# A change to a kernel

A Trainium2 kernel in Tile. Each change is traced through the code before it is run; then its result is given, and at the end why.

## The inputs

From the reference program:

~~~python
D_MODEL = 1024
BATCH = 1
SEQ = 256
DEPTH = 1
CHUNK = 64
N_MEM = 256
N_BRANCH = 4
MIX_W = D_MODEL // 2
CONV_WIDTH = 31
GLA_H = 4
GLA_DK = MIX_W // (2 * GLA_H)
GLA_DV = MIX_W // GLA_H
GLA_LOWRANK = 16
GLA_TAU = 16.0
SB_DH = 64
SB_H = MIX_W // SB_DH
SB_BLOCK = 128
LRU_BLOCKS = 8
LRU_BW = MIX_W // LRU_BLOCKS
LRU_CONV = 4
LRU_C = 8.0
MEM_H = 4
MEM_DH = D_MODEL // MEM_H
N_EXPERTS = 32
TOP_K = 4
MOE_FF = D_MODEL
SWIGLU_LIMIT = 7.0
SWIGLU_ALPHA = 1.702
MOE_BLOCK = 128
LN_EPS = 1e-5
DEEPNORM_ALPHA = (2 * DEPTH) ** 0.25
DEEPNORM_BETA = (8 * DEPTH) ** -0.25
IN_SIZES = (MIX_W, MIX_W,
            GLA_H * GLA_DK, GLA_H * GLA_DK, GLA_H * GLA_DV, GLA_H * GLA_DV, GLA_LOWRANK,
            SB_H * SB_DH, SB_H * SB_DH, SB_H * SB_DH,
            MIX_W, MIX_W,
            N_BRANCH * D_MODEL)
IN_COLS = sum(IN_SIZES)
SPLIT_POINTS = tuple(int(v) for v in np.cumsum(IN_SIZES)[:-1])
kernel_name = "hybrid_streaming_encoder_deepnorm_moe"
~~~

The reference program's inputs, by name, type and shape:

~~~text
x: float32 [1, 256, 1024]
mem: float32 [1, 256, 1024]
ln0_g: float32 [1024]
ln0_b: float32 [1024]
w_in: float32 [1, 1024, 9232]
b_in: float32 [1, 9232]
conv_a_w: float32 [1, 31, 512]
conv_a_b: float32 [1, 512]
ln_a_g: float32 [1, 512]
ln_a_b: float32 [1, 512]
gla_wa2: float32 [1, 16, 256]
gla_ba: float32 [1, 256]
gla_norm_g: float32 [1, 128]
conv_d_w: float32 [1, 4, 512]
conv_d_b: float32 [1, 512]
lru_wa: float32 [1, 8, 64, 64]
lru_ba: float32 [1, 512]
lru_wx: float32 [1, 8, 64, 64]
lru_bx: float32 [1, 512]
lru_lambda: float32 [1, 512]
w_branch: float32 [1, 4, 512, 1024]
w_out: float32 [1, 1024, 1024]
b_out: float32 [1, 1024]
ln1_g: float32 [1, 1024]
ln1_b: float32 [1, 1024]
ca_wq: float32 [1, 1024, 1024]
ca_wk: float32 [1, 1024, 1024]
ca_wv: float32 [1, 1024, 1024]
ca_wo: float32 [1, 1024, 1024]
ln2_g: float32 [1, 1024]
ln2_b: float32 [1, 1024]
router_w: float32 [1, 1024, 32]
router_b: float32 [1, 32]
moe_w1: float32 [1, 32, 1024, 2048]
moe_b1: float32 [1, 32, 2048]
moe_w2: float32 [1, 32, 1024, 1024]
moe_b2: float32 [1, 32, 1024]
ln3_g: float32 [1, 1024]
ln3_b: float32 [1, 1024]
~~~

## The kernel

This version passes the check below. Parts that the changes do not touch are left out, as marked.

~~~python
from contextlib import ExitStack
import concourse.bass as bass
import concourse.tile as tile
from concourse import mybir
from concourse._compat import with_exitstack
F32 = mybir.dt.float32
F32R = mybir.dt.float32r
BF16 = mybir.dt.bfloat16
I32 = mybir.dt.int32
AF = mybir.ActivationFunctionType
ALU = mybir.AluOpType
AX = mybir.AxisListType
ET = mybir.EngineType
PSUM = bass.MemoryType.PSUM
P = 128
D = 1024
T = 256
# ... lines 18 to 26 stand in the diff
LIMIT = 7.0
NEG = -1.0e30
BIG = 1024.0
_COLS = {}
_n = 0
for _name, _w in (("b0", 20), ("b1", 52), ("blr", 1), ("ln0g", 8), ("ln0b", 8), ("caw", 124), ("cab", 4),
                  ("lnag", 4), ("lnab", 4), ("gba", 2), ("gng", 1), ("cdw", 16), ("cdb", 4), ("lba", 4),
                  ("lbx", 4), ("lam", 4), ("ln1g", 8), ("ln1b", 8), ("ln2g", 8), ("ln2b", 8)):
    _COLS[_name] = _n
    _n += _w
NCOL = _n
@with_exitstack
def hybrid_layer_kernel(ctx: ExitStack, tc: tile.TileContext, t, dbg=None):
    nc = tc.nc
    V, A, G, PE, S = nc.vector, nc.scalar, nc.gpsimd, nc.tensor, nc.sync
    ctx.enter_context(tc.manual_schedule())
    def dump(name, ap):
        if dbg and name in dbg:
            S.dma_start(dbg[name], ap)
    xrow = t["x"].rearrange("b (n p) d -> p (b n) d", p=P)
    cp = ctx.enter_context(tc.tile_pool(name="consts", bufs=1))
    slots = {}
    def open_ring(names, **kw):
        pool = ctx.enter_context(tc.tile_pool(name="ring_" + names[0], bufs=1, reuse_waits="tile", **kw))
        slots.update((n, pool) for n in names)
    def slot(where, shape, name, dt=F32):
        return slots[where].tile(shape, dt, tag=where, name=name)
# ... lines 54 to 56 left out
    pax = pre.enter_context(tc.tile_pool(name="pax", bufs=2, space=PSUM, reuse_waits="tile"))
# ... lines 58 to 63 left out
    xt = [xp.tile([P, D], F32, tag="xt", bufs=2, name=f"xt{i}") for i in range(NT)]
    for i in range(NT):
        S.dma_start(xt[i], xrow[:, i, :])
    cols = cp.tile([P, NCOL], F32, name="cols")
    def col(name, j=0, rows=P):
        o = _COLS[name] + j
        return cols[:rows, o:o + 1]
    def bias_col(c):
        return col("b0", c // P) if c < 2560 else col("b1", (c - 2576) // P)
    ident = cp.tile([P, P], F32, name="ident")
    G.memset(ident, 0.0)
    G.affine_select(out=ident, in_=ident, compare_op=ALU.not_equal, fill=1.0, base=0, pattern=[[-1, P]],
                    channel_multiplier=1)
    eps = cp.tile([P, 1], F32, name="eps")
    G.memset(eps, EPS)
    def aggr(pool, st, tag):
        mv = pool.tile([P, 2], F32, tag=tag + "mv", name=tag + "mv", bufs=2)
        V.bn_aggr(mv, st)
        rstd = pool.tile([P, 1], F32, tag=tag + "rs", name=tag + "rs", bufs=2)
        A.activation(rstd, mv[:, 1:2], AF.Sqrt, bias=eps)
# ... lines 84 to 87 left out
    def split(src, hi, lo):
        A.copy(hi, src)
        V.tensor_tensor(lo, src, hi.bitcast(F32), ALU.subtract)
    def mm3(out, wa, xa, ks, first=True, last=True):
        (wh, wl), (xh, xl) = wa, xa
        for i in ks:
            PE.matmul(out, wh(i), xh(i), start=first and i == ks[0], stop=False)
        for i in ks:
            PE.matmul(out, wh(i), xl(i), start=False, stop=False)
        for i in ks:
            PE.matmul(out, wl(i), xh(i), start=False, stop=last and i == ks[-1])
    class Unit:
# ... lines 100 to 102 left out
        def load(self):
            where = "m" if self.i == 2 else f"raw{(self.i - (self.i > 2)) % 2}"
            self.raw = slot(where, [P, self.k * self.c], "w_f")
            S.dma_start(self.raw, self.src)
        def split(self):
            hi = slot(f"hi{self.i % 3}", [P, self.k * self.c], "w_hi", F32R)
            lo = slot(f"lo{self.i % 3}", [P, self.k * self.c], "w_lo", F32R)
            n = self.k * self.c * POOL_PART // 16
            if self.i == 0:
                A.copy(hi[:, :D], self.raw[:, :D])
                V.tensor_copy(hi[:, D:], self.raw[:, D:])
                n = 2 * D
            else:
                A.copy(hi, self.raw)
            if n:
                G.tensor_tensor(lo[:, :n], self.raw[:, :n], hi.bitcast(F32)[:, :n], ALU.subtract)
# ... lines 119 to 123 left out
    def advance():
        for c in sorted(chains, key=lambda c: c is conv[0]):
            if c is conv[0] and heavy:
                heavy.pop()
                continue
            try:
                next(c)
# ... lines 131 to 136 left out
    def prime(nl, ns):
# ... lines 138 to 140 left out
        while st_["split"] < min(ns, len(queue)):
            queue[st_["split"]].split()
            st_["split"] += 1
    def step(n=1):
        for _ in range(n):
# ... lines 146 to 150 left out
            next(r)
            advance()
            for _ in r:
                pass
            st_["done"] += 1
    def cm(ps, j, w, x, k, off=0):
        sl = slice(off + j * P, off + (j + 1) * P)
        mm3(ps[:, j, :], (lambda i: w[0][:, i, sl], lambda i: w[1][:, i, sl]),
            (lambda i: x[0][:, i, :], lambda i: x[1][:, i, :]), range(k))
    def tm(ps, n, w, x, k):
        sl = slice(n * P, (n + 1) * P)
# ... lines 162 to 168 left out
    def to_cm(xn, n, dst, g, b, alloc=None):
        for q in range(2):
            ps = alloc() if alloc else pax.tile([P, 4, P], F32, tag="ax", name="ps_tr")
            for j in range(4):
                k = 4 * q + j
                PE.transpose(ps[:, j, :], xn[:, k * P:(k + 1) * P], ident)
            for j in range(4):
                k = 4 * q + j
                o = dst[:, k, n * P:(n + 1) * P]
                if q:
                    V.tensor_scalar(o, ps[:, j, :], col(g, k), col(b, k), ALU.mult, ALU.add)
                else:
                    A.activation(o, ps[:, j, :], AF.Identity, bias=col(b, k), scale=col(g, k))
# ... lines 182 to 185 left out
    def unit_in(q, f, token_major=False):
# ... lines 187 to 193 left out
        queue.append(Unit(wi[q], KD, 256, run))
# ... lines 195 to 197 left out
    held = {}
# ... lines 199 to 202 left out
    def eva_g(q):
        def f(ps):
            sg = ttile(ap, 512, "a_sg").rearrange("p (b t) -> p b t", b=2)
            for j in range(2):
                c = 2 * q + j
                A.activation(sg[:, j, :], ps[:, j, :], AF.Sigmoid, bias=bias_col(512 + c * P))
                V.scalar_tensor_tensor(u[:, c, 30:286], held["v", q][:, j, :], bias_col(c * P), sg[:, j, :], ALU.add, ALU.mult)
        return f
    def ttile(pool, n, tag, bufs=None, dt=F32):
# ... lines 212 to 250 left out
    G.affine_select(out=ntri, in_=nones, compare_op=ALU.is_ge, fill=0.0, base=0, pattern=[[-1, P]],
                    channel_multiplier=1)
# ... lines 253 to 256 left out
    for j in (0, 2):
        G.affine_select(out=zmask[:, j, :], in_=zmask[:, j, :], compare_op=ALU.is_gt, fill=NEG, base=0,
                        pattern=[[1, P]], channel_multiplier=-1)
    cmaskf = bp.tile([P, P], F32, name="cmaskf")
    G.memset(cmaskf, 1.0)
    G.affine_select(out=cmaskf, in_=cmaskf, compare_op=ALU.is_ge, fill=0.0, base=0, pattern=[[1, P]],
                    channel_multiplier=-1)
# ... lines 264 to 303 left out
    def chain_a():
        sq = b4(ttile(ap, 4 * T, "u", dt=F32))
        ps_m = pax.tile([P, T], F32, tag="ax", name="ps_am")
# ... lines 307 to 312 left out
        ps_m = pax.tile([P, T], F32, tag="ax", name="ps_av")
        for c in range(4):
            PE.matmul(ps_m, ones, sq[:, c, :], start=c == 0, stop=c == 3)
        rs = ttile(ap, T, "a_rs")
# ... lines 317 to 350 left out
    def chain_c():
# ... lines 352 to 354 left out
        for hp in range(5):
            args, sps = [], []
            if hp < 4:
                for par in range(2):
                    rows = slice(par * 64, par * 64 + 64)
# ... lines 360 to 369 left out
            ws = []
# ... lines 371 to 389 left out
                ps = pax.tile([P, T], F32, tag="ax", name="ps_yc")
# ... lines 391 to 410 left out
        ps_l = pax.tile([16, T], F32, tag="ax", name="ps_lr")
# ... lines 412 to 416 left out
        ps_x = pax.tile([P, 2, T], F32, tag="ax", name="ps_ga")
# ... lines 418 to 423 left out
        A.activation(e2, e2, AF.Exp, scale=-1.0)
        A.activation(e2, e2, AF.Ln, bias=1.0)
# ... lines 426 to 431 left out
        A.activation(e1, b16, AF.Exp, scale=1.0 / 16.0)
        A.activation(e2, b16, AF.Exp, scale=-1.0 / 16.0)
        A.activation(e3, e3, AF.Exp, scale=1.0 / 16.0)
# ... lines 435 to 457 left out
    def chain_b():
# ... lines 459 to 462 left out
        for par in range(2):
            ps = pax.tile([P, 4, P], F32, tag="ax", name="ps_st")
            rows = slice(par * 64, (par + 1) * 64)
# ... lines 466 to 475 left out
        ps = pax.tile([P, 4, P], F32, tag="ax", name="ps_ke")
# ... lines 477 to 484 left out
        for c in range(3):
            ps = pax.tile([P, 2, P], F32, tag="ax", name="ps_kv")
            n, rows = c // 2, slice((c % 2) * 64, (c % 2) * 64 + 64)
# ... lines 488 to 498 left out
        for n in range(NT):
            for par in range(2):
                hr = slice(par * 64, par * 64 + 64)
                ps = pax.tile([P, 2, P], F32, tag="ax", name="ps_o")
                for j in range(2):
                    h = 2 * j + par
                    PE.matmul(ps[:, j, :], st[:, n, h, :], vb[:, n, h * P:(h + 1) * P], start=True, stop=False,
                              skip_group_check=True)
# ... lines 507 to 560 left out
    def chain_d():
# ... lines 562 to 571 left out
        A.activation(l_e, l_e, AF.Exp, scale=-1.0)
# ... lines 573 to 591 left out
        for m in range(2):
            for q in range(2):
                ps = psum()
                for j in range(2):
                    c = 2 * q + j
                    for par in range(2):
                        rows = slice(par * 64, (par + 1) * 64)
                        PE.matmul(ps[rows, j, :], lru[rows, m, c, :], xc[rows, c, :], start=True, stop=True,
                                  skip_group_check=True)
# ... lines 601 to 616 left out
        A.activation(th, th, AF.Sqrt, scale=-1.0)
# ... lines 618 to 642 left out
            g = ap.tile([P, 2, T], F32, tag="gate", name="gate", bufs=4)
# ... lines 644 to 647 left out
    def unit_wb(n, hf, first):
# ... lines 649 to 663 left out
        queue.append(Unit(t["w_branch"][2 * n + hf], 4, 512, run))
# ... lines 665 to 679 left out
    for i, n in enumerate((2, 1, 3, 0)):
# ... lines 681 to 696 left out
    chains.append(chain_b0())
# ... lines 698 to 700 left out
    chains.append(conv[0])
    until(7)
    chains.append(chain_c())
    until(16)
    chains.append(chain_d())
    until(18)
    sil_ready.append(1)
    merged = slot("m", [P, KD, T], "merged")
# ... lines 709 to 717 left out
    assert not chains, chains
# ... lines 719 to 722 left out
    p3 = small.enter_context(tc.tile_pool(name="p3", bufs=1, side="right", reuse_waits="tile"))
    def bcast(name):
        o = p3.tile([P, D], F32, tag="bcast", name="bc_" + name, bufs=4)
        S.dma_start(o, t[name].rearrange("(o d) -> o d", o=1).to_broadcast([P, D]))
        return o
    mf = slot("f", [P, KD, T], "memT_f")
    mTh, mTl = (slot(x, [P, KD, T], "memT_" + x, F32R) for x in ("x0", "x1"))
    mx = (mTh, mTl)
    h = slot("h", [P, NT, D], "h")
    st1 = [p3.tile([P, 4, 6], F32, tag="st", bufs=4, name=f"st1{n}") for n in range(NT)]
    def chain_mem():
        S.dma_start(mf, t["memT"])
        S.dma_start(h, xrow)
        g0, b0, bo = bcast("ln0_g"), bcast("ln0_b"), bcast("b_out")
        for q in range(4):
            yield
            yield
            sl = slice(2 * q, 2 * q + 2)
            split(mf[:, sl, :], mTh[:, sl, :], mTl[:, sl, :])
            if q < 2:
                V.tensor_scalar(h[:, q, :], h[:, q, :], *mr0[q], ALU.subtract, ALU.mult)
                G.tensor_tensor(h[:, q, :], h[:, q, :], g0, ALU.mult)
            else:
                G.tensor_tensor(h[:, q - 2, :], h[:, q - 2, :], b0, ALU.add)
        yield
        for n in range(NT):
            yield
            V.scalar_tensor_tensor(h[:, n, :], h[:, n, :], ALPHA, bo, ALU.mult, ALU.add)
    def unit_k(q):
        def run(w):
# ... lines 753 to 756 left out
            A.copy(kT[:, 2 * q:2 * q + 2, :], ps)
        queue.append(Unit(t["ca_wk"][q], KD, 256, run))
    def unit_out(q):
        def run(w):
            sl = slice(q * 256, (q + 1) * 256)
# ... lines 762 to 765 left out
            for n in range(NT):
                V.tensor_tensor(h[:, n, sl], h[:, n, sl], ps[:, n, :], ALU.add)
                V.bn_stats(st1[n][:, q, :], h[:, n, sl])
        queue.append(Unit(t["w_out"][q], KD, 256, run))
    def unit_q(q):
        def run(w):
# ... lines 772 to 775 left out
            A.activation(qT[:, 2 * q:2 * q + 2, :], ps, AF.Copy, scale=0.0625)
            chains.append(chain_att(q))
        queue.append(Unit(t["ca_wq"][q], KD, 256, run))
    def unit_v(q):
        def run(w):
# ... lines 781 to 785 left out
            v_done.append(q)
        queue.append(Unit(t["ca_wv"][q], KD, 256, run))
    def half(ps, n, w, ks, first, last):
        sl = slice(n * P, (n + 1) * P)
        mm3(ps, (lambda i: oT[0][:, i, sl], lambda i: oT[1][:, i, sl]),
            (lambda i: w[0][:, i, :], lambda i: w[1][:, i, :]), ks, first, last)
    def eva_o(q, n, ps):
        sl = slice(q * 256, (q + 1) * 256)
        V.scalar_tensor_tensor(h[:, n, sl], h[:, n, sl], ALPHA, ps, ALU.mult, ALU.add)
        V.bn_stats(st2[n][:, q, :], h[:, n, sl])
    def unit_o(q):
        def run(w):
            ps = [psum()[:, 0, :] for _ in range(NT)]
# ... lines 799 to 805 left out
            elif q == 1:
# ... lines 807 to 811 left out
            elif q == 2:
                w2 = (w, queue[st_["done"] + 1].w)
                pss = (ps, [psum()[:, 0, :] for _ in range(NT)])
                for n in range(NT):
                    for i in range(2):
                        half(pss[i][n], n, w2[i], range(8), True, True)
                        eva_o(2 + i, n, pss[i][n])
# ... lines 819 to 825 left out
        queue.append(Unit(t["ca_wo"][q], KD, 256, run))
    unit_k(0)
    for q in range(4):
        unit_out(q)
    for q in range(1, 4):
        unit_k(q)
    for q in range(4):
        unit_q(q)
    for q in range(4):
        unit_v(q)
    for q in range(4):
        unit_o(q)
    chains.append(chain_a())
    chains.append(chain_mem())
    until(NMIX)
    assert not chains, chains
    dump("merged", merged)
    br.close()
    open_ring(["k", "v", "ah", "al", "e1", "e2", "b"])
    rt = ctx.enter_context(tc.tile_pool(name="routing", bufs=1, reuse_waits="tile"))
    merged_x = (slot("ah", [P, KD, T], "merged_hi", F32R), slot("al", [P, KD, T], "merged_lo", F32R))
    for q in range(4):
        sl = slice(2 * q, 2 * q + 2)
        split(merged[:, sl, :], merged_x[0][:, sl, :], merged_x[1][:, sl, :])
# ... lines 850 to 877 stand in the diff
    b1f = slot("e1", [96, 2 * D], "b1f")
# ... lines 879 to 889 stand in the diff
        G.memset(tri, 1.0)
# ... lines 891 to 904 stand in the diff
        yield
        for rows in (96, 64, 32):
            for q in range(2):
                yield
                sl = slice(q * D, (q + 1) * D)
                A.copy(b1s[:rows, sl], b1f[:rows, sl])
                if rows > 32:
                    V.tensor_tensor(b1f[:rows - 32, sl], b1f[:rows - 32, sl], b1s[:rows - 32, sl], ALU.subtract)
        S.dma_start(b2, t["moe_b2"])
    chains.append(chain_const())
    step(5)
    h1x = (slot("ah", [P, KD, T], "h1T_hi", F32R), slot("al", [P, KD, T], "h1T_lo", F32R))
    hf = slot("f", [P, KD, T], "h1T_f")
    g1, b1 = bcast("ln1_g"), bcast("ln1_b")
    def chain_ln1():
        mr = [aggr(p3, st1[n], "l1") for n in range(NT)]
        for n in range(NT):
            norm(h[:, n, :], *mr[n])
        yield
        to_cm(h[:, 0, :], 0, hf, "ln1g", "ln1b")
        yield
        to_cm(h[:, 1, :], 1, hf, "ln1g", "ln1b")
        for q in range(2):
            sl = slice(4 * q, 4 * q + 4)
            split(hf[:, sl, :], h1x[0][:, sl, :], h1x[1][:, sl, :])
        for n in range(NT):
            G.tensor_tensor(h[:, n, :], h[:, n, :], g1, ALU.mult)
            G.tensor_tensor(h[:, n, :], h[:, n, :], b1, ALU.add)
            dump(f"h1_{n}", h[:, n, :])
    chains.append(chain_ln1())
    step(3)
    qT = slot("m", [P, KD, T], "qT")
    v_done = []
    oT = []
    def chain_att(hd):
        yield
        pr = p3.tile([P, NT, T], F32, tag="pr", name="pr", bufs=4)
        ps = pax.tile([P, NT, T], F32, tag="ax", name="ps_sc")
        for n in range(NT):
            for j in range(2):
                PE.matmul(ps[:, n, :], qT[:, 2 * hd + j, n * P:(n + 1) * P], kT[:, 2 * hd + j, :], start=j == 0, stop=j == 1)
        mx_ = p3.tile([P, NT], F32, tag="mx", name="mx", bufs=2)
        sm = p3.tile([P, NT], F32, tag="sm", name="sm", bufs=2)
        V.tensor_reduce(mx_, ps, AX.X, ALU.max, negate=True)
        for n in range(NT):
            A.activation(pr[:, n, :], ps[:, n, :], AF.Exp, bias=mx_[:, n:n + 1], accum_out=sm[:, n:n + 1])
        V.reciprocal(sm, sm)
        V.tensor_tensor(pr, pr, sm[:, :, None].to_broadcast([P, NT, T]), ALU.mult)
        while hd not in v_done:
            yield
        pt = p3.tile([P, 2, T], F32, tag="pt", name="pt", bufs=2)
        ps = pax.tile([P, 2, T], F32, tag="ax", name="ps_pt")
        for n in range(NT):
            for m in range(2):
                PE.transpose(ps[:, m, n * P:(n + 1) * P], pr[:, n, m * P:(m + 1) * P], ident)
        V.tensor_copy(pt, ps)
        yield
        if not oT:
            oT.extend([slot("ah", [P, KD, T], "oT_hi", F32R), slot("al", [P, KD, T], "oT_lo", F32R)])
        ps = pax.tile([P, 2, T], F32, tag="ax", name="ps_ov")
        for j in range(2):
            for m in range(2):
                PE.matmul(ps[:, j, :], vm[:, m, (2 * hd + j) * P:(2 * hd + j + 1) * P], pt[:, m, :], start=m == 0, stop=m == 1)
        sl = slice(2 * hd, 2 * hd + 2)
        split(ps, oT[0][:, sl, :], oT[1][:, sl, :])
    step(4)
    load_experts(3)
    step(4)
    load_experts(5)
    st2 = [p3.tile([P, 4, 6], F32, tag="st", bufs=4, name=f"st2{n}") for n in range(NT)]
    scr = p3.tile([P, 1], F32, name="scr")
    h2T = [None]
    def ln2_norm(n):
        norm(h[:, n, :], *aggr(p3, st2[n], "l2"))
    def ln2_in(n):
        to_cm(h[:, n, :], n, h2T[0], "ln2g", "ln2b", lambda: psum()[:, :, :].rearrange("p a (b c) -> p (a b) c", c=P))
    step(2)
# ... lines 982 to 994 stand in the diff
        ps = pax.tile([P, NE], F32, tag="ax", name="ps_lg")
        for k in range(KD):
            PE.matmul(ps, h2T[0][:, k, n * P:(n + 1) * P], rw[:, k, :], start=k == 0, stop=k == KD - 1)
        return ps
    def choose(n, ps):
        lg, m8, eq, ceq, nd, ex, sm, m, ng = (r("lg"), r("m8", 8), r("eq"), r("ceq"), r("nd", 4), r("ex"),
                                              r("sum", 1), r("mask"), r("ng", 1))
        V.tensor_tensor(lg, ps, rb, ALU.add)
        dump(f"lg_{n}", lg)
        V.max(m8, lg)
        thr = m8[:, 3:4]
        V.tensor_scalar(eq, lg, thr, None, ALU.is_equal)
        V.tensor_scalar(nd, m8[:, 0:4], thr, None, ALU.is_equal)
        V.tensor_reduce(sm, nd, AX.X, ALU.add)
        yield
        V.tensor_tensor_scan(ceq, ones32, eq, 0.0, ALU.mult, ALU.add)
        V.tensor_scalar(ng, m8[:, 0:1], -1.0, None, ALU.mult)
# ... lines 1012 to 1018 stand in the diff
        if n:
            PE.matmul(ps, onesb, mskb[:, 0, :], start=True, stop=False)
        PE.matmul(ps, tri, mskb[:, n, :], start=n == 0, stop=True)
        V.scalar_tensor_tensor(key[:, n, :], m, -BIG, ps, ALU.mult, ALU.add)
    def gates_of(n, m, ex):
        s2 = r("s2", 1)
        V.scalar_tensor_tensor(ex, ex, 1.0, m, ALU.mult, ALU.mult, accum_out=s2)
        V.reciprocal(s2, s2)
        V.tensor_scalar(gate[:, n, :], ex, s2, None, ALU.mult)
    A.activation(scr, eps, AF.Exp)
    c0 = choose(0, logits(0))
    next(c0)
    ln2_in(1)
    m0, ex0 = next(c0)
    pm4s.close()
    pacc = ctx.enter_context(tc.tile_pool(name="pacc", bufs=1, space=PSUM, side="right", reuse_waits="tile"))
    acc = [[pacc.tile([P, 512], F32, name=f"acc{n}{q}") for q in range(2)] for n in range(NT)]
    def residual(n):
# ... lines 1037 to 1051 stand in the diff
    c1 = choose(1, lg1)
# ... lines 1053 to 1231 stand in the diff
    S.dma_start(g3, t["ln3_g"].rearrange("(o d) -> o d", o=1).to_broadcast([P, D]))
    S.dma_start(b3_, t["ln3_b"].rearrange("(o d) -> o d", o=1).to_broadcast([P, D]))
    orow = t["out"].rearrange("b (n p) d -> p (b n) d", p=P)
    r = slot(next(free), [P, NT, D], "r")
    st = [mp.tile([P, 2, 6], F32, name=f"l3st{n}") for n in range(NT)]
    mr = []
    def sl(q):
        return slice(q * 512, (q + 1) * 512)
    def stats(n, q):
        V.bn_stats(st[n][:, q, :], acc[n][q])
        if q:
            mr.append(aggr(mp, st[n], "l3"))
    def centre(n, q):
        V.scalar_tensor_tensor(r[:, n, sl(q)], acc[n][q], mr[n][0], g3[:, sl(q)], ALU.subtract, ALU.mult)
    def scale(n, q):
        o = r[:, n, sl(q)]
        if q == 0:
            V.scalar_tensor_tensor(o, o, mr[n][1], b3_[:, sl(q)], ALU.mult, ALU.add)
        else:
            A.mul(o, o, mr[n][1])
            G.tensor_tensor(o, o, b3_[:, sl(q)], ALU.add)
    def store(n, q):
        S.dma_start(orow[:, n, sl(q)], r[:, n, sl(q)])
# ... lines 1255 to 1258 left out
    scale(0, 1)
# ... lines 1260 to 1264 left out
    scale(1, 1)
    centre(0, 0)
    scale(0, 0)
# ... lines 1268 to 1270 left out
    scale(1, 0)
    store(1, 0)
def _tiles(np, w, cols):
    k, n = w.shape
    a = w.reshape(k // P, P, n // cols, cols).transpose(2, 1, 0, 3)
    return np.ascontiguousarray(a).reshape(n // cols, P, k // P * cols)
def _layout(inputs):
# ... lines 1278 to 1290 left out
    out = {
# ... lines 1292 to 1300 left out
        "router_w": i["router_w"][0].reshape(KD, P, NE).transpose(1, 0, 2), "router_b": i["router_b"][0],
        "ln0_g": i["ln0_g"], "ln0_b": i["ln0_b"], "b_out": i["b_out"][0],
        "moe_w1": i["moe_w1"][0], "moe_b1": i["moe_b1"][0], "moe_w2": i["moe_w2"][0], "moe_b2": i["moe_b2"][0],
        **{f"ln{l}_{c}": i[f"ln{l}_{c}"][0] for l in (1, 2, 3) for c in "gb"},
    }
    return {k: np.ascontiguousarray(v) for k, v in out.items()}
_OUTS = [("out", (1, T, D), "float32")]
def kernel(**inputs):
# ... lines 1309 to 1313 left out
    for name, a in _layout(inputs).items():
        arrays[f"in_{name}"] = a
        aps[name] = nc.dram_tensor(f"in_{name}", a.shape, mybir.dt.from_np(a.dtype), kind="ExternalInput").ap()
    for name, shape, dtype in _OUTS:
        aps[name] = nc.dram_tensor(name, shape, mybir.dt.from_np(np.dtype(dtype)), kind="ExternalOutput").ap()
# ... lines 1319 to 1322 left out
~~~

## The check

Each version is built for the chip and then run in the instruction-level simulator with its race detector on. The run must end, and the outputs must be finite and agree with the reference within bounds. A version can fail by a data race, a semaphore race, a deadlock, NaN or inf, wrong values, a read of memory that it has not written, or a refusal by the build. The simulator fills memory that was never written with NaN and refuses most reads of bytes that still belong to an earlier tile. Tile gives a tile its slot at its first write; tiles of one tag take their slots in the order in which the code first writes them, while other ready work may be reordered; a deadlock over slots is found when the kernel is built.

## Change 1, to the kernel above

~~~diff
--- before.py
+++ after.py
@@ -18,9 +18,11 @@
 NT = 2
 KD = 8
 NE = 32
-CAP = 64
+CAPS = [128] * 5 + [64] * 11 + [32] * 16
+GROUPS = "ABBABABABABCBSB"
+KINDS = {"A": (128,), "B": (64, 32, 32), "C": (64, 64), "S": (64,)}
+FB = 64
 POOL_PART = 5
-JOIN = 4
 EPS = 1e-5
 ALPHA = 2.0 ** 0.25
 GATE_ALPHA = 1.702
@@ -850,28 +852,42 @@
     kT = slot("k", [P, KD, T], "kT")
     vm = slot("v", [P, NT, D], "vm")
     ring = ["e1", "e2", "f", "x0", "x1", "k", "m", "raw0", "raw1", "hi1", "lo1", "hi2", "lo2", "hi0", "lo0", "ah", "al", "b", "n"]
-    ring_order = ring + (ring[:JOIN] + ["v"] + ring[JOIN:]) * (12 * NE // len(ring))
+    ring_order = ring * (12 * NE // len(ring) + 2)
+    free_ranks = {c: [r for r in range(NE) if CAPS[r] == c] for c in set(CAPS)}
+    groups = []
+    for kind in GROUPS:
+        groups.append([(free_ranks[c].pop(0), c) for c in KINDS[kind]])
+    assert not any(free_ranks.values()), free_ranks
+    units = [u for g in groups for u in g]
     stream = []
-    for e in range(NE + 1):
-        if e < NE:
-            stream += [(0, e, k) for k in range(KD)]
-        if e != 1:
-            stream += [(1, max(e - 1, 0), k) for k in range(KD // 2)]
-    w1, w2 = [[] for _ in range(NE)], [[] for _ in range(NE)]
+    for i, (r, _) in enumerate(units + [(None, 0)]):
+        if r is not None:
+            stream += [(0, r, k) for k in range(KD)]
+        if i != 1:
+            stream += [(1, units[max(i - 1, 0)][0], k) for k in range(KD // 2)]
+    w1, w2, index = [[] for _ in range(NE)], [[] for _ in range(NE)], {0: 0}
     loaded = [0]
+    def expert_rows(name, r, rows, e=None):
+        if r == 0:
+            return t[name][0, rows, :]
+        if e is None:
+            if r not in index:
+                index[r] = nc.values_load(order[0:1, r:r + 1], engines=[ET.SP], min_val=0, max_val=NE - 1)
+            e = index[r]
+        return t[name][bass.ds(e, 1), rows, :].rearrange("o p c -> (o p) c")
     def load_experts(n):
         while loaded[0] < min(n, len(stream)):
             where = ring_order[loaded[0]]
-            which, e, k = stream[loaded[0]]
+            which, r, k = stream[loaded[0]]
             loaded[0] += 1
             if which == 0:
                 w = slot(where, [P, 2 * D], "w1")
-                S.dma_start(w, t["moe_w1"][e, k * P:(k + 1) * P, :])
-                w1[e].append(w)
+                S.dma_start(w, expert_rows("moe_w1", r, slice(k * P, (k + 1) * P)))
+                w1[r].append(w)
             else:
                 w = slot(where, [P, 2, D], "w2")
-                S.dma_start(w, t["moe_w2"][e, k * 256:(k + 1) * 256, :].rearrange("(j p) c -> p j c", p=P))
-                w2[e].append(w)
+                S.dma_start(w, expert_rows("moe_w2", r, slice(k * 256, (k + 1) * 256)).rearrange("(j p) c -> p j c", p=P))
+                w2[r].append(w)
     misc = slot("b", [P, 2 * D], "misc")
     rw = misc[:, 0:KD * NE].rearrange("p (k e) -> p k e", k=KD)
     rb = misc[:, KD * NE:(KD + 1) * NE]
@@ -879,11 +895,15 @@
     tri = p3.tile([P, P], BF16, name="tri")
     onesb = p3.tile([P, P], BF16, name="onesb")
     ones32 = p3.tile([P, NE], F32, name="ones32")
-    iota = rt.tile([P, T], F32, name="iota")
+    iota = rt.tile([P, T + FB], F32, name="iota")
     aident = rt.tile([P, P], F32, name="aident")
     b12 = rt.tile([P, 2 * D], BF16, name="b12")
     b1s, b2 = b12[:96], b12[96:].bitcast(F32)
-    sel = rt.tile([96, NE], BF16, name="sel")
+    sel = rt.tile([P, NE], BF16, name="sel")
+    self_ = p3.tile([P, NE], F32, name="selF")
+    tie = p3.tile([P, NE + 1], F32, name="tie")
+    ecol = p3.tile([P, 2], BF16, name="ecol")
+    caps = p3.tile([1, NE], F32, name="caps")
     def chain_const():
         S.dma_start(rw, t["router_w"])
         S.dma_start(rb, t["router_b"].rearrange("(o d) -> o d", o=1).to_broadcast([P, NE]))
@@ -891,14 +911,22 @@
         G.affine_select(out=tri, in_=tri, compare_op=ALU.is_gt, fill=0.0, base=0, pattern=[[1, P]], channel_multiplier=-1)
         G.memset(onesb, 1.0)
         G.memset(ones32, 1.0)
-        G.iota(iota, pattern=[[1, T]], base=-int(BIG), channel_multiplier=0, allow_small_or_imprecise_dtypes=True)
+        G.iota(iota, pattern=[[1, T + FB]], base=-int(BIG), channel_multiplier=0, allow_small_or_imprecise_dtypes=True)
         G.memset(aident, 0.0)
         G.affine_select(out=aident, in_=aident, compare_op=ALU.not_equal, fill=ALPHA, base=0, pattern=[[-1, P]],
                         channel_multiplier=1)
-        G.memset(sel, 0.0)
-        for j in range(3):
-            G.affine_select(out=sel, in_=sel, compare_op=ALU.not_equal, fill=1.0, base=-32 * j, pattern=[[-1, NE]],
-                            channel_multiplier=1)
+        G.iota(tie[:, :NE], pattern=[[-1, NE]], base=NE - 1, channel_multiplier=0, allow_small_or_imprecise_dtypes=True)
+        G.iota(tie[:, NE:], pattern=[[0, 1]], base=NE - 1, channel_multiplier=-1, allow_small_or_imprecise_dtypes=True)
+        G.iota(ecol[:, 0:1], pattern=[[0, 1]], base=0, channel_multiplier=1, allow_small_or_imprecise_dtypes=True)
+        for j in range(4):
+            rows = slice(32 * j, 32 * j + 32)
+            if j:
+                G.tensor_scalar(tie[rows, NE:], tie[rows, NE:], float(32 * j), None, ALU.add)
+            G.memset(tie[32 * j:32 * j + 1, NE:], BIG * BIG)
+        G.memset(tie[:, 0:1], BIG * BIG)
+        for c in sorted(set(CAPS)):
+            ranks = [r for r in range(NE) if CAPS[r] == c]
+            G.memset(caps[:, ranks[0]:ranks[-1] + 1], float(c))
         for j in range(3):
             S.dma_start(b1f[32 * j:32 * j + 32, :], t["moe_b1"])
         yield
@@ -982,13 +1010,17 @@
     assert not chains, chains
     h2T[0] = slot("v", [P, KD, T], "h2T")
     A.activation(scr, eps, AF.Sqrt)
-    load_experts(len(ring) - 2)
+    load_experts(12)
     step(2)
     ln2_norm(1)
-    gate = rt.tile([P, NT, NE], F32, name="gate")
-    key = rt.tile([P, NT, NE], F32, name="key")
-    mskb = p3.tile([P, NT, NE], BF16, name="mskb")
-    cnt = rt.tile([1, NE], I32, name="cnt")
+    gate = p3.tile([P, NT, NE], F32, name="gate")
+    key = p3.tile([P, NT, NE], F32, name="key")
+    mskb4 = p3.tile([P, NT, 4 * NE], BF16, name="mskb")
+    mskb = mskb4[:, :, :NE]
+    order = rt.tile([1, 2 * NE + 1], I32, name="order")
+    kg = rt.tile([P, 2, NT, NE], F32, name="kg")
+    kgT = rt.tile([P, 2 * T], F32, name="kgT")[96:]
+    gT = kgT[:, T:]
     def r(nm, w=NE):
         return p3.tile([P, w], F32, tag="r_" + nm, name="r_" + nm, bufs=2)
     def logits(n):
@@ -1012,7 +1044,7 @@
         V.scalar_tensor_tensor(eq, ceq, sm, eq, ALU.is_le, ALU.mult)
         A.activation(ex, lg, AF.Exp, bias=ng)
         V.scalar_tensor_tensor(m, lg, thr, eq, ALU.is_gt, ALU.add)
-        V.tensor_copy(mskb[:, n, :], m)
+        V.tensor_copy(mskb4[:, n, :].rearrange("p (j e) -> p j e", j=4), m[:, None, :].to_broadcast([P, 4, NE]))
         yield m, ex
     def place(n, m):
         ps = pax.tile([P, NE], F32, tag="ax", name="ps_pos")
@@ -1037,15 +1069,32 @@
         for k in range(KD):
             PE.matmul(acc[n][k // 4][:, k % 4 * P:(k % 4 + 1) * P], h2T[0][:, k, n * P:(n + 1) * P], aident,
                       start=k % 4 == 0, stop=False, skip_group_check=True)
-    def onehot(sg, e0, blk):
-        ne = sg.shape[2]
+    def onehot(sg, key, group):
         for n in range(NT):
-            V.tensor_tensor(sg[:, n], iota[:, None, blk * CAP:(blk + 1) * CAP].to_broadcast([P, ne, CAP]),
-                            key[:, n, e0:e0 + ne, None].to_broadcast([P, ne, CAP]), ALU.is_equal)
-            yield
-        yield
-    sg0 = rt.tile([P, NT, 2, CAP], F32, tag="sg2", name="sg2")
-    one0 = onehot(sg0, 0, 0)
+            c0 = 0
+            for cap in sorted({c for _, c in group}, reverse=True):
+                rs = [r for r, c in group if c == cap]
+                w = len(rs) * cap
+                V.tensor_tensor(sg[:, n, c0:c0 + w].rearrange("p (e s) -> p e s", s=cap),
+                                iota[:, None, :cap].to_broadcast([P, len(rs), cap]),
+                                key[:, n, rs[0]:rs[-1] + 1, None].to_broadcast([P, len(rs), cap]), ALU.is_equal)
+                c0 += w
+            yield
+        yield
+    def gather_mm(pss, sg, w):
+        for k in range(KD):
+            for n in range(NT):
+                PE.matmul(pss[k // 4][:, k % 4 * w:(k % 4 + 1) * w], h[:, n, k * P:(k + 1) * P], sg[:, n, :w],
+                          start=n == 0 and k % 4 == 0, stop=n == NT - 1, skip_group_check=True)
+    def gather_out(pss, xg, w):
+        for k in range(KD):
+            o, ps = xg[:, k, :w], pss[k // 4][:, k % 4 * w:(k % 4 + 1) * w]
+            if k < 4:
+                A.activation(o, ps, AF.Identity, bias=col("ln2b", k), scale=col("ln2g", k))
+            else:
+                V.tensor_scalar(o, ps, col("ln2g", k), col("ln2b", k), ALU.mult, ALU.add)
+    sg0 = rt.tile([P, NT, P], F32, tag="sg2", name="sg2")
+    one0 = onehot(sg0, key, groups[0])
     lg1 = logits(1)
     place(0, m0)
     residual(0)
@@ -1053,179 +1102,238 @@
     next(c1)
     next(one0)
     m1, ex1 = next(c1)
+    krow = p3.tile([P, NE + 1], F32, name="krow")
+    rank = p3.tile([P, 1], F32, name="rank")
+    ps = pax.tile([P, NE + 1], F32, tag="ax", name="ps_cnt")
+    for n in range(NT):
+        PE.matmul(ps[:, :NE], onesb, mskb[:, n, :], start=n == 0, stop=n == NT - 1)
+    for n in range(NT):
+        PE.matmul(ps[:, NE:], mskb4[:, n, :], onesb[:, 0:1], start=n == 0, stop=n == NT - 1)
     place(1, m1)
-    ps = pax.tile([P, NE], F32, tag="ax", name="ps_cnt")
-    for n in range(NT):
-        PE.matmul(ps, onesb, mskb[:, n, :], start=n == 0, stop=n == NT - 1)
+    V.scalar_tensor_tensor(krow, ps, float(NE), tie, ALU.mult, ALU.add)
+    V.tensor_copy(ecol[:, 1:2], ps[:, NE:])
+    V.scalar_tensor_tensor(self_, krow[:, :NE], krow[:, NE:], ones32, ALU.is_gt, ALU.mult, accum_out=rank)
+    V.tensor_scalar(sel, iota[:, :NE], BIG, rank, ALU.add, ALU.is_equal)
+    ps = pax.tile([P, 2 * NE], F32, tag="ax", name="ps_ord")
+    for i in range(2):
+        PE.matmul(ps[0:1, i * NE:(i + 1) * NE], ecol[0:32, i:i + 1], sel[0:32, :], start=True, stop=True)
     next(one0)
-    V.tensor_copy(cnt, ps[0:1, :])
-    dump("cnt", cnt)
+    V.tensor_copy(order[:, :2 * NE], ps[0:1, :])
+    load_experts(len(ring) - 1)
+    dump("order", order)
+    over = p3.tile([1, NE], F32, name="over")
+    novr = p3.tile([1, 1], F32, name="novr")
+    V.scalar_tensor_tensor(over, ps[0:1, NE:], 1.0, caps, ALU.mult, ALU.is_gt, accum_out=novr)
+    V.tensor_copy(order[:, 2 * NE:], novr)
+    V.tensor_copy(self_, sel)
+    gather_mm(acc[1], sg0, P)
     gates_of(0, m0, ex0)
     gates_of(1, m1, ex1)
     A.activation(scr, eps, AF.Sigmoid)
-    gT = rt.tile([P, T], F32, name="gT")[96:]
+    ps = pax.tile([P, 2 * T], F32, tag="ax", name="ps_kgT")[96:]
+    for i, a in enumerate((key, gate)):
+        for n in range(NT):
+            PE.matmul(ps[:, i * T + n * P:i * T + (n + 1) * P], a[:, n, :], ident, start=True, stop=True)
+    V.tensor_copy(kgT, ps)
+    ps = pax.tile([P, 2, NT, NE], F32, tag="ax", name="ps_kg")
+    for i in range(2):
+        for n in range(NT):
+            PE.matmul(ps[:, i, n, :], kgT[:, i * T + n * P:i * T + (n + 1) * P], self_[96:, :], start=True, stop=True)
+    V.tensor_copy(kg, ps)
+    key, gate = kg[:, 0], kg[:, 1]
     def bias2(n):
         for q in range(2):
             PE.matmul(acc[n][q], gT[:, n * P:(n + 1) * P], b2[:, q * 512:(q + 1) * 512], start=False, stop=False,
                       skip_group_check=True)
-    def gates_t():
-        dump("gate", gate)
-        ps = one_bank([P, T], "ps_gT")[96:]
-        for n in range(NT):
-            PE.matmul(ps[:, n * P:(n + 1) * P], gate[:, n, :], ident, start=True, stop=True)
-        V.tensor_copy(gT, ps)
     small.close()
     pre.close()
     open_ring(["n"], side="right")
     mp = ctx.enter_context(tc.tile_pool(name="moe", bufs=1, side="right", reuse_waits="tile"))
-    xg = mp.tile([P, KD, 2, CAP], F32, name="xg")
+    xg = mp.tile([P, KD, P], F32, name="xg")
     ph = ctx.enter_context(tc.tile_pool(name="ph", bufs=1, space=PSUM, reuse_waits="tile"))
     py = ctx.enter_context(tc.tile_pool(name="py", bufs=2, space=PSUM, reuse_waits="tile"))
-    def gather(e0, blk, xg, sg=None):
-        ne = xg.shape[2]
-        if sg is None:
-            sg = mp.tile([P, NT, ne, CAP], F32, tag="sc", name="sg1")
-            list(onehot(sg, e0, blk))
-        if ne > 1 and e0 == 0:
-            pss = acc[1]
-        else:
-            ps = ph.tile([P, 2, 512], F32, tag="h", name="ps_g")
-            pss = [ps[:, i, :] for i in range(2)]
-        w = ne * CAP
-        ps_k = [ps[:, c * w:(c + 1) * w] for ps in pss for c in range(4)]
-        for k, ps in enumerate(ps_k):
-            for n in range(NT):
-                PE.matmul(ps, h[:, n, k * P:(k + 1) * P], sg[:, n].rearrange("p e s -> p (e s)"),
-                          start=n == 0 and k % 4 == 0, stop=n == NT - 1, skip_group_check=True)
-        yield
-        for k, ps in enumerate(ps_k):
-            o = xg[:, k].rearrange("p e s -> p (e s)")
-            if k < 4:
-                A.activation(o, ps, AF.Identity, bias=col("ln2b", k), scale=col("ln2g", k))
-            else:
-                V.tensor_scalar(o, ps, col("ln2g", k), col("ln2b", k), ALU.mult, ALU.add)
     def one_bank(shape, name):
         return py.tile(shape, F32, tag="y", name=name)
-    def up(e, xg, hp_):
-        for m in range(2):
-            for i in range(2):
+    def two_banks(name):
+        ps = ph.tile([P, 2, 512], F32, tag="h", name=name)
+        return [ps[:, i, :] for i in range(2)]
+    gather_out(acc[1], xg, P)
+    def up_out(cap, hp_, m, i):
+        if cap == 128:
+            return hp_[2 * i + m]
+        if cap == 64:
+            return hp_[m][i * 64:i * 64 + 64, :]
+        return hp_[0][(2 * m + i) * 32:(2 * m + i) * 32 + 32, :]
+    def up(r, cap, x, weight, hp_=None):
+        if hp_ is None:
+            hp_ = [one_bank([P, 512], "ps_h") for _ in range(2)] if cap == 128 else []
+            hp_ += two_banks("ps_h")
+        mi = [(m, i) for m in range(2) for i in range(2)]
+        for m, i in mi:
+            c = (2 * m + i) * 512
+            PE.matmul(up_out(cap, hp_, m, i), sel[:96, r:r + 1].to_broadcast([96, cap]), b1s[:, c:c + 512],
+                      start=True, stop=False, skip_group_check=True)
+        for k in range(KD):
+            w = weight(k)
+            for m, i in mi:
                 c = (2 * m + i) * 512
-                PE.matmul(hp_[m][i * 64:i * 64 + 64, :], sel[:, e:e + 1].to_broadcast([96, CAP]), b1s[:, c:c + 512],
-                          start=True, stop=False, skip_group_check=True)
+                PE.matmul(up_out(cap, hp_, m, i), x[:, k, :], w[:, c:c + 512], start=False, stop=k == KD - 1,
+                          skip_group_check=True)
+        return hp_
+    def swiglu(cap, hp_, act):
+        for i in range(2 if cap == 128 else 1):
+            rows = slice(0, 128 if cap > 32 else 64)
+            g, sg = act[rows, i * 512:(i + 1) * 512], mp.tile([P, 512], F32, tag="sg", name="sg")[rows]
+            hg, hl = hp_[2 * i][rows, :], hp_[2 * i + 1] if cap > 32 else hp_[0][64:, :]
+            V.tensor_scalar(g, hg, LIMIT, None, ALU.min)
+            A.activation(sg, g, AF.Sigmoid, scale=GATE_ALPHA)
+            if cap > 32:
+                lin = hl
+            else:
+                lin = mp.tile([P, 512], F32, tag="lin", name="lin")[rows]
+            V.tensor_scalar(lin, hl, LIMIT, -LIMIT, ALU.min, ALU.max)
+            V.scalar_tensor_tensor(g, lin, 1.0, g, ALU.add, ALU.mult)
+            V.tensor_tensor(g, g, sg, ALU.mult)
+    def transpose_act(cap, act, at):
+        rows = 128 if cap > 32 else 64
+        for i in range(2 if cap == 128 else 1):
+            ps = one_bank([P, 4, rows], "ps_at")
+            for j in range(4):
+                PE.transpose(ps[:, j, :], act[:rows, i * 512 + j * P:i * 512 + (j + 1) * P], ident[:rows, :rows])
+            if cap == 128:
+                V.tensor_copy(at[:, 4 * i:4 * i + 4, :], ps)
+            else:
+                V.tensor_copy(at.rearrange("p (i j) s -> p j i s", i=2), ps.rearrange("p j (i s) -> p j i s", i=2))
+        return at
+    def at_tile(cap, tag):
+        return mp.tile([P, KD * (P if tag == "at" else FB)], F32, tag=tag, name=tag)[:, :KD * cap].rearrange("p (k s) -> p k s", k=KD)
+    def scatter(r, cap, off, tag):
+        m = 1 if cap == 128 else 2
+        sg = mp.tile([P, NT, P], F32, tag="sc", name="sc")[:, :, :m * cap]
+        for n in range(NT):
+            V.tensor_scalar(sg[:, n].rearrange("p (a s) -> p a s", a=m), iota[:, None, off:off + cap].to_broadcast([P, m, cap]),
+                            key[:, n, r:r + 1], gate[:, n, r:r + 1], ALU.is_equal, ALU.mult)
+        ps = one_bank([P, NT, P], "ps_sc")[:m * cap]
+        for n in range(NT):
+            PE.transpose(ps[:, n, :], sg[:, n], ident)
+        o = mp.tile([P, NT, P], F32, tag=tag, name=tag)[:m * cap]
+        A.copy(o, ps)
+        return o
+    def down(cap, at, weight, tag="y"):
+        ps = [one_bank([P, 512], "ps_y") for _ in range(2 if cap == 128 else 1)]
         for k in range(KD):
-            for m in range(2):
-                for i in range(2):
-                    c = (2 * m + i) * 512
-                    PE.matmul(hp_[m][i * 64:i * 64 + 64, :], xg[:, k, e % xg.shape[2], :], w1[e][k][:, c:c + 512],
-                              start=False, stop=k == KD - 1, skip_group_check=True)
-    def swiglu(hp_, g):
-        sg = mp.tile([P, 512], F32, tag="sg", name="sg")
-        V.tensor_scalar(g, hp_[0], LIMIT, None, ALU.min)
-        A.activation(sg, g, AF.Sigmoid, scale=GATE_ALPHA)
-        V.tensor_scalar(hp_[1], hp_[1], LIMIT, -LIMIT, ALU.min, ALU.max)
-        V.scalar_tensor_tensor(g, hp_[1], 1.0, g, ALU.add, ALU.mult)
-        V.tensor_tensor(g, g, sg, ALU.mult)
-    def transpose_act(act, tag):
-        ps = py.tile([P, 4, 2, CAP], F32, tag="y", name="ps_at")
-        for j in range(4):
-            PE.transpose(ps[:, j].rearrange("p i s -> p (i s)"), act[:, j * P:(j + 1) * P], ident)
-        at = mp.tile([P, 4, 2, CAP], F32, tag=tag, name=tag)
-        V.tensor_copy(at, ps)
-        return at
-    def scatter(e, blk, tag):
-        sg = mp.tile([P, NT, 2, CAP], F32, tag="sc", name="sc")
+            w = weight(k // 2)[:, k % 2, :]
+            for q in range(2):
+                if cap == 128:
+                    o = ps[q]
+                elif cap == 64:
+                    o = ps[0][q * 64:q * 64 + 64, :]
+                else:
+                    o = ps[0][(2 * (k % 2) + q) * 32:(2 * (k % 2) + q) * 32 + 32, :]
+                PE.matmul(o, at[:, k, :], w[:, q * 512:(q + 1) * 512], start=k < (2 if cap == 32 else 1),
+                          stop=k >= KD - (2 if cap == 32 else 1), skip_group_check=True)
+        y = mp.tile([P, D if tag == "y" else 512], F32, tag=tag, name=tag)
+        if cap == 128:
+            A.copy(y[:, :512], ps[0])
+            V.tensor_copy(y[:, 512:], ps[1])
+        elif cap == 64:
+            A.copy(y[:, :512], ps[0])
+        else:
+            A.copy(y[:64, :512], ps[0][:64, :])
+            V.tensor_tensor(y[:64, :512], y[:64, :512], ps[0][64:, :], ALU.add)
+        return y
+    def combine(cap, y, sc, last=False):
         for n in range(NT):
-            V.tensor_scalar(sg[:, n], iota[:, None, blk * CAP:(blk + 1) * CAP].to_broadcast([P, 2, CAP]),
-                            key[:, n, e:e + 1], gate[:, n, e:e + 1], ALU.is_equal, ALU.mult)
-        yield
-        ps = py.tile([P, NT, P], F32, tag="y", name="ps_sc")
-        for n in range(NT):
-            PE.transpose(ps[:, n, :], sg[:, n].rearrange("p a s -> p (a s)"), ident)
-        o = mp.tile([P, NT, P], F32, tag=tag, name=tag)
-        A.copy(o, ps)
-        yield o
-    def down(e, at, y=None):
-        ps = py.tile([P, 512], F32, tag="y", name="ps_y")
-        for k in range(KD):
             for q in range(2):
-                PE.matmul(ps[q * 64:q * 64 + 64, :], at[:, k % 4, k // 4, :], w2[e][k // 2][:, k % 2, q * 512:(q + 1) * 512],
-                          start=k == 0, stop=k == KD - 1, skip_group_check=True)
-        if y is None:
-            y = mp.tile([P, 512], F32, tag="y", name="y")
-        A.copy(y, ps)
-        return y
-    def combine(y, sc, ns=range(NT), last=False):
-        for n in ns:
-            for q in range(2):
-                rows = slice(q * 64, q * 64 + 64)
-                PE.matmul(acc[n][q], sc[rows, n, :], y[rows, :], start=False, stop=last, skip_group_check=True)
-    engines = [ET.PE, ET.Activation, ET.DVE]
-    NB = T // CAP
-    act0 = mp.tile([P, 512], F32, name="act0")
-    acts = [[mp.tile([P, 512], F32, name=f"act{b}{i}") for b in range(1, NB)] for i in range(2)]
-    def overflow_up(e, b, n_e):
-        with tc.If(n_e > b * CAP, preferred_fallthrough_block=False):
-            if b + 1 < NB:
-                overflow_up(e, b + 1, n_e)
-            xo = mp.tile([P, KD, 1, CAP], F32, tag="ao", name="xo")
-            list(gather(e, b, xo))
-            ho = [one_bank([P, 512], "ps_ho") for _ in range(2)]
-            up(e, xo, ho)
-            swiglu(ho, acts[e % 2][b - 1])
-    def overflow_down(e, b, n_e):
-        with tc.If(n_e > b * CAP, preferred_fallthrough_block=False):
-            if b + 1 < NB:
-                overflow_down(e, b + 1, n_e)
-            act = acts[e % 2][b - 1]
-            so = scatter(e, b, "to")
-            next(so)
-            at = transpose_act(act, "ao")
-            so = next(so)
-            combine(down(e, at, act), so)
-    g0 = gather(0, 0, xg, sg0)
-    next(g0)
-    n_e = [None] * NE
-    at = None
+                if cap == 128:
+                    a, b = sc[:, n, :], y[:, q * 512:(q + 1) * 512]
+                else:
+                    rows = slice(q * cap, q * cap + cap)
+                    a, b = sc[rows, n, :], y[rows, :512]
+                PE.matmul(acc[n][q], a, b, start=False, stop=last, skip_group_check=True)
+    act0 = mp.tile([P, D], F32, name="act0")
+    def more_tokens():
+        some = [ET.PE, ET.Activation, ET.DVE, ET.SP]
+        n_over = nc.values_load(order[0:1, 2 * NE:], engines=some, min_val=0, max_val=NE)
+        with tc.If(n_over > 0, preferred_fallthrough_block=False):
+            for r in range(NE):
+                n_r = nc.values_load(order[0:1, NE + r:NE + r + 1], engines=some, min_val=0, max_val=T)
+                with tc.If(n_r > CAPS[r], preferred_fallthrough_block=False):
+                    e = nc.values_load(order[0:1, r:r + 1], engines=[ET.Activation], min_val=0, max_val=NE - 1) if r else None
+                    def weight1(k):
+                        w = slot("v", [P, 2 * D], "w1")
+                        A.dma_start(w, expert_rows("moe_w1", r, slice(k * P, (k + 1) * P), e))
+                        return w
+                    def weight2(k):
+                        w = slot("v", [P, 2, D], "w2")
+                        A.dma_start(w, expert_rows("moe_w2", r, slice(k * 256, (k + 1) * 256), e).rearrange("(j p) c -> p j c", p=P))
+                        return w
+                    for off in range(CAPS[r], T, FB):
+                        sg = mp.tile([P, NT, P], F32, tag="sc", name="sg1")
+                        for n in range(NT):
+                            V.tensor_tensor(sg[:, n, :FB], iota[:, off:off + FB], key[:, n, r:r + 1].to_broadcast([P, FB]),
+                                            ALU.is_equal)
+                        pss = two_banks("ps_g")
+                        gather_mm(pss, sg, FB)
+                        xo = at_tile(FB, "ao")
+                        gather_out(pss, xo, FB)
+                        ho = up(r, FB, xo, weight1, [one_bank([P, 512], "ps_ho") for _ in range(2)])
+                        act = mp.tile([P, 512], F32, tag="yo", name="yo")
+                        swiglu(FB, ho, act)
+                        so = scatter(r, FB, off, "to")
+                        at = transpose_act(FB, act, at_tile(FB, "ao"))
+                        ws = {}
+                        def weight2_once(k):
+                            if k not in ws:
+                                ws[k] = weight2(k)
+                            return ws[k]
+                        combine(FB, down(FB, at, weight2_once, "yo"), so)
+    at = y = None
     eps3 = mp.tile([P, 1], F32, name="eps3")
-    for e in range(NE + 1):
-        load_experts(12 * (e + 2) + 12)
-        if e % 2 and e + 1 < NE:
-            sg2 = rt.tile([P, NT, 2, CAP], F32, tag="sg2", name="sg2")
-            list(onehot(sg2, e + 1, 0))
-        if e < NE:
-            n_e[e] = nc.values_load(cnt[0:1, e:e + 1], engines=engines, min_val=0, max_val=T)
-            overflow_up(e, 1, n_e[e])
-            if e == 0:
-                list(g0)
-                gates_t()
-            h2 = ph.tile([P, 2, 512], F32, tag="h", name="ps_h")
-            hp_ = [h2[:, m, :] for m in range(2)]
-            up(e, xg, hp_)
-        if e != 1:
-            d = max(e - 1, 0)
-            _, sc = scatter(d, 0, "ta")
-        if e < NE:
-            swiglu(hp_, act0)
-        if e == 0:
+    firsts, place_in = {}, {}
+    for gi, g in enumerate(groups):
+        c0 = 0
+        for r, c in g:
+            place_in[r] = slice(c0, c0 + c)
+            c0 += c
+        firsts[g[-1][0]] = gi + 1
+    for i in range(NE + 1):
+        r, cap = units[i] if i < NE else (None, 0)
+        pr, pcap = units[i - 1] if i else (None, 0)
+        load_experts(12 * i + 36)
+        nxt = groups[firsts[r]] if r is not None and firsts.get(r, len(groups)) < len(groups) else None
+        if nxt:
+            sg2 = rt.tile([P, NT, P], F32, tag="sg2", name="sg2")
+            list(onehot(sg2, key, nxt))
+        if i and cap == 128:
+            sc = scatter(pr, pcap, 0, "ta")
+        if i < NE:
+            hp_ = up(r, cap, xg[:, :, place_in[r]], w1[r].__getitem__)
+        if i and cap != 128:
+            sc = scatter(pr, pcap, 0, "ta")
+        if i < NE:
+            swiglu(cap, hp_, act0)
+        if i > 1:
+            y = down(pcap, at, w2[pr].__getitem__)
+        if i == NE:
+            A.activation(eps3, eps, AF.Sqrt)
+        if i == 0:
             residual(1)
-            at = transpose_act(act0, "at")
-            y = down(0, at)
-            overflow_down(0, 1, n_e[0])
-            continue
-        if e > 1:
-            y = down(e - 1, at)
-            overflow_down(e - 1, 1, n_e[e - 1])
-        if e == NE:
-            A.activation(eps3, eps, AF.Sqrt)
+        if nxt:
+            pss = two_banks("ps_g")
+            w = sum(c for _, c in nxt)
+            gather_mm(pss, sg2, w)
+            gather_out(pss, xg, w)
+        if i < NE:
+            at = transpose_act(cap, act0, at_tile(cap, "at"))
+        if i == 0:
+            y = down(cap, at, w2[r].__getitem__)
         else:
-            if e == 1:
-                combine(y, sc, [0])
-            if e % 2 and e + 1 < NE:
-                list(gather(e + 1, 0, xg, sg2))
-            at = transpose_act(act0, "at")
-        combine(y, sc, [1] if e == 1 else range(NT), e == NE)
-        if e in range(NE - 8, NE - 8 + NT):
-            bias2(e - NE + 8)
+            combine(pcap, y, sc, i == NE)
+        if i in range(NE - 8, NE - 8 + NT):
+            bias2(i - NE + 8)
+        if i == NE // 2:
+            more_tokens()
     free = iter(ring_order[len(stream):])
     g3 = slot(next(free), [P, D], "g3")
     b3_ = slot(next(free), [P, D], "b3")
~~~

### Trace

1. Hunks in order.
 - Constants: `CAP` and `JOIN` become `CAPS`, `GROUPS`, `KINDS`, `FB`.
 - Stream: `ring_order` loses "v", the stream goes by rank, and weight addresses come from `order` through SP registers.
 - Constants chain: `iota` grows to 320 columns; `tie`, `ecol`, `caps` and a 128-row `sel` are new.
 - Early loads drop to 12; `gate` and `key` move to p3; `order`, `kg`, `kgT` are new in rt.
 - `choose` writes four copies of the mask. `onehot`, `gather_mm`, `gather_out` work by group.
 - The ranking block uses two more `ax` tiles. The expert loop has three capacities; overflow becomes one `more_tokens` at i=16, with weights in slot "v".

2. Do the groups use every rank? The string has 5 A, 8 B, 1 C and 1 S, so 5 of 128, 8+2+1 = 11 of 64, and 16 of 32. This matches `CAPS`, so the assert holds. Pops are in order, so `rs[0]:rs[-1] + 1` is contiguous.

3. Is any weight loaded before `order` exists? The stream starts with 8 w1 and 4 w2 pieces of `units[0]`, rank 0. `load_experts(12)` stops there, and `if r == 0` reads DRAM expert 0. Entries 12 to 17 are w1 of rank 5; their `values_load(order[0:1, 5:6])` follows `V.tensor_copy(order[:, :2 * NE], ps[0:1, :])`. Closed. Entry 17 lands in "b" after `rb` is last read by `choose(1)`. Entry 18 needs "n", opened before the loop.

4. Is rank 0 really expert 0? `tie[:, 0:1]` and rows 32j of `tie[:, NE:]` are 2^20. Column 0 holds 32·cnt+2^20, and row 32j the same, so its strict count of greater keys is 0. For the others the row tie is 31-p+32j, matching 31-e; keys are distinct integers, so ranks are a permutation of 0..31. All values stay below 2^24, exact in fp32.

5. `ps_cnt`: two accumulation groups share a bank. The first finishes both matmuls before the second's start clears bits, and the Trainium skill (PSUM page) says only bits are cleared, not data. Data survives. Counts in `ecol` are at most 256 and exact in bf16. `sel` compares iota+1024 with `rank`; all 128 rows are written. The `ps_ord` matmuls have K=32 and M=1, and each row sum has one nonzero term.

6. `ax` has two slots. The order is lg1, pos0, cnt, pos1, ord, kgT, kg. `ps_ord` takes the slot of pos1, read by `place(1, m1)` first; `ps_kgT` takes that of `ps_cnt`, read by krow and ecol, and `ps_kg` takes ord's after `over` read it. No tile is held past its successor's need.

7. Permutation of key and gate: `ps_kgT` rows 96..127 hold the transposes; `self_[96:, :]` is the one-hot e→rank, copied from `sel` after its use as scratch. The second matmul has both operands starting at partition 96. `key, gate = kg[:, 0], kg[:, 1]` comes after `place` and `gates_of` have run; later closures see ranks. `bias2` still uses `gT` in expert order against `b2` in expert order. Consistent.
 Does the name `r` break? The stream loop rebinds it before `def r`, and the main loop only after the last `gates_of`.

8. Gather for group 0: `sg0` uses the unpermuted key column 0, right by step 4. Both `next(one0)` calls run before `gather_mm(acc[1], sg0, P)`, each after its half of `key`. In `gather_mm` only k%4==0, n==0 starts; other columns find clear bits and overwrite. `gather_out` reads acc[1] before `residual(1)` restarts it at i=0.

9. Trip i=0, cap 128: `hp_` is two y banks and two h banks. `up_out` gives 2i+m, matching `swiglu` reading 2i and 2i+1. After `swiglu` the y banks are free for transposes and `down`. Then group 1 is gathered into `xg` after `up` read it.
 Trip i=1, cap 64: `scatter(units[0])` with m=1, then `combine(128)`.
 Trip i=2, cap 32: `xg[:, :, 64:96]`; outputs fill four quadrants of one bank. Each start clears only its quadrant, per the same page.
 The cap-32 `lin` copy brings rows 64.. to rows 0..63, so the later two-SBUF-input op starts in one quadrant.

10. `down` at cap 32: k parity and q choose the quadrant, start for k<2, stop for k>=6. The final add has one PSUM input and one SBUF input, legal under the one-PSUM-input rule. In `combine`, row tile 0 goes to bank acc[n][0] and row tile q·cap to acc[n][1], so adjacent matmuls go to different banks. `bias2(1)` follows with row 96 into acc[1][0]; its K is 32 and that of the combine before it (cap 64) is 64, another tiling mode.

11. Scratch tags. "at" is read by `down` before `transpose_act` writes the next. "sc", "ta", "y" each die within the trip. In overflow "ao" holds xo then at, "yo" act then y, each last read before the next write. Banks: acc 4, h 2, y 2, total 8. mp falls by about 2 KiB, rt rises about 1.4 KiB, p3 under 2 KiB; the p3 phase's total cannot be formed from printed lines.

12. Overflow range: `range(CAPS[r], T, FB)` for cap 32 ends at 224, reaching 288 of 320 columns. Unselected keys are at least 0 and iota at most -705, so no false match. `n_r` is by rank; positions beyond the cap match only here.

13. Does the `If` with SP in `some` stall? At i=16 loads up to 227 are requested; entry 219 onward needs a ring slot read in trip 17, after the `If`. If SP had to finish those loads first, and the PE branch needed SP, a cycle would arise. The weights inside the branch are issued by `A.dma_start` into "v", a slot that waits only on `h2T` (last read at i=0) and on the branch's own matmuls. Nothing in the printed branch reads a ring tile pending on SP. PE's trip 16 needs entries up to 199, whose slots were freed by trip 15. A blocked first write may yield to other ready work. No cycle appears, though whether the builder joins the engines at an `If` is not shown.

14. Ring end: 384 entries of 418; 384 mod 19 = 4, so g3, b3, r take x1, k, m. Ample.

15. Weighing: ranking, permutation, group layout and quadrant starts all close. The riskiest new access is the conditional Act weight load into "v" beside SP's run-ahead, closed as far as printed by `slot("v", [P, 2 * D], "w1")`, "v" being out of `ring`. A hang there is the main residual; a space refusal in p3 comes second. The forecast is a pass.

Verdict before the run: it passes the check (chance of passing: 66 in 100).

### Result

The version deadlocked.

~~~text
DeadlockException: Deadlock detected!
Tile w1_7249 (needed by I-7250, InstDMACopy from kernel.py::885) is waiting for a slot of tag 'lo1' of pool 'ring_m' (bufs=1); all of that tag's slots are held by w1_6954.
If the tiles on a line above must be live at the same time, raise bufs= for their tag or give some of them another tag.
  line 1427, in kernel: with tile.TileContext(nc) as tc:
~~~

## Trying a fix

The message says that the expert load at line 885, w1_7249, waits for tag 'lo1', held by w1_6954. Trip 16 runs `load_experts(12 * i + 36)`, requesting entries up to 227. Entry 219 is the first whose predecessor in the 19-slot ring, entry 200, is a w1 of trip 17; both fall on 'lo1'. The change adds `ET.SP` to `some`, so SP must issue its loads before the `tc.If` of `more_tokens`, while PE reads entry 200 only after it. Step 13 reached entry 219 but dismissed this cycle. A repair can keep requests before the `If` within slots that trip 16 frees. Entry 199 is its last use, so 219 entries fit. Dropping `ET.SP` instead is not tried here.

~~~diff
--- before.py
+++ after.py
@@ -1301,5 +1301,5 @@
         r, cap = units[i] if i < NE else (None, 0)
         pr, pcap = units[i - 1] if i else (None, 0)
-        load_experts(12 * i + 36)
+        load_experts(12 * i + (8 + len(ring) if i == NE // 2 else 36))
         nxt = groups[firsts[r]] if r is not None and firsts.get(r, len(groups)) < len(groups) else None
         if nxt:
~~~

Trip 16 now requests 192 + 8 + 19 = 219 entries, ending at 218, whose slot is freed by `down` of entry 199 before the `If`. Trip 15 requests only 216, and trip 17 resumes after the `If`. No new tile or space is added. The remaining risk is a fault that the deadlock hid: a semaphore race around the conditional Activation loads, SP register pressure, or a PSUM hazard. A pass is somewhat likelier than not. Chance of passing: 69 in 100.

The patched version passed the check.

The pass confirms that stopping trip 16 at 219 entries removes the deadlock; the patched version was not run on a chip. The patch cures the fault and gives up requests 219 to 227 before the `If`, which trip 17 makes instead. Dropping `ET.SP` was not run, so that other place to mend is unproven.

## Why change 1 failed

The deciding rule is Tile's: an `If` block is scheduled as one discrete unit, and instructions outside it cannot be interleaved with those inside. A load that SP must issue before such a block can therefore not wait for a reader behind it.

The old kernel also ran loads ahead past its branches, but its `engines` list was PE, Activation and DVE. Leaving SP out is likely what protected it.

On a chip. The build stops while the instructions are being ordered, so no program exists and nothing reaches a chip.

The trace in hindsight. Step 13 had the right numbers and the remark that a cycle would arise if SP had to finish those loads first. It then closed with "A blocked first write may yield to other ready work", assuming that work beyond the `If` could overtake it.

The printed code spoke against that: SP is in `some`, and `ctx.enter_context(tc.manual_schedule())` is at the top. The step looked for ring tiles read inside the branch, but the cycle needs none: SP only has to reach the branch.

Step 15 ranked a hang as the main residual but placed it at the Activation loads into "v", not at the ring loads in the message, and still forecast a pass. The p3 space doubt it placed second did not stop the patched version, which leaves those tiles unchanged. Step 11 has a harmless slip: the `y` that `down` writes at i=0 does not die within its trip, because `combine` reads it at i=1, where no `down` runs. Step 1 also miscounts, without effect: `ps_ord`, `ps_kgT` and `ps_kg` are three more `ax` tiles, not two, and step 6 lists all of them.

To carry over. When a prefetch ring runs ahead of a conditional block that includes the loading engine, count the entries requested before the block against entries consumed before it plus the ring length. Under `tc.manual_schedule()`, with the reading engine in the block too, any excess waits on a reader behind the block.
